# A change to a kernel

A Trainium2 kernel in Tile. Each change is traced through the code before it is run; then its result is given, and at the end why.

## The inputs

From the reference program:

~~~python
D_MODEL = 1024
BATCH = 1
SEQ = 1024
DEPTH = 2
D_MIX = D_MODEL
DN_HEADS = 4
DN_HEAD_DIM = 128
DN_WIDTH = DN_HEADS * DN_HEAD_DIM
DN_CONV = 4
CHUNK = 64
SC_WIDTH = D_MIX - DN_WIDTH
SC_GROUPS = 4
SC_GROUP_DIM = SC_WIDTH // SC_GROUPS
SC_CONV = 3
D_FF = ((8 * D_MODEL + 3 * 256 - 1) // (3 * 256)) * 256
W_IN_COLS = 4 * DN_WIDTH + 2 * DN_HEADS + 3 * SC_WIDTH
EPS = 1e-6
kernel_name = 'hybrid_gdn_shortconv_swiglu'
_drawn_inputs = setup_inputs
def setup_inputs(seed: int = 0) -> dict:
    key = jax.random.key(seed)
    ks = jax.random.split(key, 16)
    f32 = jnp.float32
    def nrm(k, shape, scale):
        return jax.random.normal(k, shape, f32) * scale
    def gain(k, shape):
        return 1.0 + 0.02 * jax.random.normal(k, shape, f32)
    x = nrm(ks[0], (BATCH, SEQ, D_MODEL), 1.0)
    norm1_g = gain(ks[1], (DEPTH, D_MODEL))
    w_in = nrm(ks[2], (DEPTH, D_MODEL, W_IN_COLS), D_MODEL ** -0.5)
    dn_conv_w = nrm(ks[3], (DEPTH, DN_CONV, 3 * DN_WIDTH), DN_CONV ** -0.5)
    dn_a_log = jnp.log(jax.random.uniform(ks[4], (DEPTH, DN_HEADS), f32, 1.0, 16.0))
    dt = jnp.exp(jax.random.uniform(ks[5], (DEPTH, DN_HEADS), f32, math.log(1e-3), math.log(1e-1)))
    dn_dt_bias = dt + jnp.log(-jnp.expm1(-dt))
    dn_norm_g = gain(ks[6], (DEPTH, DN_HEAD_DIM))
    sc_conv_w = nrm(ks[7], (DEPTH, SC_CONV, SC_WIDTH), SC_CONV ** -0.5)
    sc_norm_g = gain(ks[8], (DEPTH, SC_WIDTH))
    w_out = nrm(ks[9], (DEPTH, D_MIX, D_MODEL), D_MIX ** -0.5)
    norm2_g = gain(ks[10], (DEPTH, D_MODEL))
    ffn_w_gate = nrm(ks[11], (DEPTH, D_MODEL, D_FF), D_MODEL ** -0.5)
    ffn_w_up = nrm(ks[12], (DEPTH, D_MODEL, D_FF), D_MODEL ** -0.5)
    ffn_w_down = nrm(ks[13], (DEPTH, D_FF, D_MODEL), D_FF ** -0.5)
    final_norm_g = gain(ks[14], (D_MODEL,))
    return {'x': x, 'norm1_g': norm1_g, 'w_in': w_in, 'dn_conv_w': dn_conv_w,
            'dn_a_log': dn_a_log, 'dn_dt_bias': dn_dt_bias, 'dn_norm_g': dn_norm_g,
            'sc_conv_w': sc_conv_w, 'sc_norm_g': sc_norm_g, 'w_out': w_out,
            'norm2_g': norm2_g, 'ffn_w_gate': ffn_w_gate, 'ffn_w_up': ffn_w_up,
            'ffn_w_down': ffn_w_down, 'final_norm_g': final_norm_g}
def setup_inputs(seed=0):
    import zlib
    import numpy as np
    out = dict(_drawn_inputs(seed))
    spreads = {}
    factors = {'dn_norm_g': 5.197, 'sc_norm_g': 3.296, 'norm2_g': 3.07, 'final_norm_g': 2.871}
    for name, (base, spread) in spreads.items():
        noise = np.random.default_rng([zlib.crc32(name.encode()), seed]).standard_normal(out[name].shape)
        drawn = base * np.exp(spread * noise) if base else spread * noise
        out[name] = __import__('jax').numpy.asarray(drawn.astype(out[name].dtype))
    for name, factor in factors.items():
        out[name] = (out[name] * factor).astype(out[name].dtype)
    return out
~~~

## The kernel

This version passes the check below. Parts that the changes do not touch are left out, as marked.

~~~python
from contextlib import ExitStack
import concourse.bass as bass
import concourse.tile as tile
from concourse import mybir
from concourse.masks import make_identity
from concourse._compat import with_exitstack
F32 = mybir.dt.float32
F32R = mybir.dt.float32r
I32 = mybir.dt.int32
AF = mybir.ActivationFunctionType
ALU = mybir.AluOpType
AX = mybir.AxisListType
PSUM = bass.MemoryType.PSUM
DRAM = bass.MemoryType.DRAM
P = 128
T = 1024
D = 1024
KD = D // P
HALF = 512
NH = 4
NC = T // P
DFF = 2816
# ... lines 23 to 34 stand in the diff
GJ = 3
NG = 3
def dram_ap(t, offset, dims):
    a = t[:]
    return bass.AP(a.tensor, a.offset + offset, dims)
@with_exitstack
def tile_hybrid(ctx, tc, x, norm1_g, w_in, dn_conv_w, dn_a_log, dn_dt_bias, dn_norm_g,
                sc_conv_w, sc_norm_g, w_out, norm2_g, ffn_w_gate, ffn_w_up, ffn_w_down,
                final_norm_g, out):
    nc = tc.nc
    V, S, G, PE = nc.vector, nc.scalar, nc.gpsimd, nc.tensor
    dma = nc.sync.dma_start
    DEPTH = norm1_g.shape[0]
    const = ctx.enter_context(tc.tile_pool(name="const", bufs=1))
    ring = ctx.enter_context(tc.tile_pool(name="ring", bufs=4))
    hpool = ctx.enter_context(tc.tile_pool(name="hpool", bufs=NHB))
    wp = ctx.enter_context(tc.tile_pool(name="wp", bufs=1))
# ... lines 52 to 58 stand in the diff
        if tag == "h":
            return hpool.tile([P, HALF], dt, tag=tag, name=name)
        if tag == "pre":
            t = prep_.tile([P, 16 + HALF], dt, tag=tag, name=name)
            return t[0:shape[0], 0:shape[-1]] if len(shape) == 2 else t[:, 0:HALF].rearrange("p (c i) -> p c i", i=shape[-1])
        return wp.tile(list(shape), dt, tag=tag, bufs=SB[tag], name=name)
    def ps_(tag, name, shape=(P, HALF)):
        return pp.tile(list(shape), F32, tag=tag, bufs=PS[tag], name=name)
    dram = ctx.enter_context(tc.tile_pool(name="dram", bufs=1, space=DRAM))
    ident = const.tile([P, P], F32, name="ident")
    make_identity(nc, ident)
    ones1 = const.tile([P, 1], F32, name="ones1")
    G.memset(ones1, 1.0)
    tri = const.tile([P, P], F32, name="tri")
    G.memset(tri, 1.0)
    G.affine_select(out=tri, in_=tri, compare_op=ALU.is_ge, fill=0.0, base=0,
                    pattern=[[1, P]], channel_multiplier=-1)
# ... lines 76 to 81 left out
    def c_norm1(l, k):
        return cst1[:, l * 8 + k:l * 8 + k + 1]
# ... lines 84 to 95 left out
    xd = dram.tile([P, KD, T], F32, name="xd")
# ... lines 97 to 110 left out
    def rsqrt(xin, shape, name, stream):
# ... lines 112 to 124 left out
        V.scalar_tensor_tensor(y, t, 1.5 * c, y, ALU.add, ALU.mult)
        return y
    def split_w(view, name, kd=KD, w=P, eng=None, tags=None):
        raw = ring.tile([P, kd, w], F32, tag="raw", bufs=3, name=f"raw_{name}")
        dma(raw, view)
        return split_raw(raw, name, eng, tags)
    def split_raw(raw, name, eng=None, tags=None):
        if tags:
            hi, lo = [sb(t, f"{p}_{name}", list(raw.shape), F32R) for t, p in zip(tags, ("hi", "lo"))]
        else:
            hi = ring.tile(list(raw.shape), F32R, tag="whi", bufs=3, name=f"hi_{name}")
            lo = ring.tile(list(raw.shape), F32R, tag="wlo", bufs=3, name=f"lo_{name}")
# ... lines 137 to 147 stand in the diff
        m = sm.tile([P, 4], F32, tag="rr", bufs=2, name=f"rr_{name}")
        V.tensor_scalar(m, ssq, 1.0 / D, EPS, ALU.mult, ALU.add)
        y = sm.tile([P, 4], F32, tag="rowr", bufs=4, name=f"rowr_{name}")
        V.tensor_copy(y, rsqrt(m, [P, 4], name, stream))
        return y
    def make_h(xs, r, gain, bc, name):
        for c in range(4):
            PE.matmul(bc[:, c * P:(c + 1) * P], lhsT=r[:, c:c + 1].broadcast_to([P, P]), rhs=ident,
                      start=True, stop=True)
        res = []
        for k in range(KD):
            hi, lo = hpair(name, k)
            t = sb("z", f"ht_{name}_{k}")
            V.scalar_tensor_tensor(t, xs(k), gain(k), bc, ALU.mult, ALU.mult)
            S.copy(hi, t)
            (G if k % 2 else V).tensor_tensor(lo, t, hi.bitcast(F32), ALU.subtract)
            res.append((hi, lo))
# ... lines 165 to 171 stand in the diff
        key = (l, name)
        if key not in pre_w:
            pre_w[key] = split_w(w_in[l][:, c0:c0 + w].rearrange("(k p) c -> p k c", p=P), name, w=w)
        return pre_w.pop(key)
    def w_in_early(l):
# ... lines 177 to 183 stand in the diff
        def split():
            both = sm.tile([P, KD, 16], F32R, tag="w_ba", bufs=1, name=f"w_ba{l}")
            S.copy(both[:, :, 0:8], raw)
            G.tensor_tensor(both[:, :, 8:16], raw, both[:, :, 0:8].bitcast(F32), ALU.subtract)
            pre_w[l, "ba"] = both
            for t, name, eng in raws:
                pre_w[l, name] = split_raw(t, name, eng)
        return split
    st1 = sb("rr0", "st1", (n_st1, P))
# ... lines 193 to 199 stand in the diff
    dma(st1[0:DEPTH * 8, :], norm1_g.rearrange("l (k p) -> (l k) p", p=P))
    dma(st1[DEPTH * 8:DEPTH * 16, :], norm2_g.rearrange("l (k p) -> (l k) p", p=P))
    dma(st1[DEPTH * 16:, :], dn_conv_w.rearrange("l j (c p) -> (l j c) p", p=P))
    dma(st2[0:DEPTH, :], dn_norm_g)
    dma(st2[DEPTH:DEPTH * 13, :], sc_conv_w.rearrange("l j (c p) -> (l j c) p", p=P))
    dma(st2[DEPTH * 13:DEPTH * 17, :], sc_norm_g.rearrange("l (c p) -> (l c) p", p=P))
    dma(st2[DEPTH * 17:, :], final_norm_g.rearrange("(k p) -> k p", p=P))
    dma(alog, bass.AP(dn_a_log.tensor, dn_a_log.offset, [[0, P], [NH, DEPTH], [1, NH]]))
    dma(dtb, bass.AP(dn_dt_bias.tensor, dn_dt_bias.offset, [[0, P], [NH, DEPTH], [1, NH]]))
    xp = [[None, None] for _ in range(4)]
    for c in range(4):
        for kk in range(2):
            xp[c][kk] = sb(("k", "q")[kk], f"xp_{c}_{kk}")
            dma(xp[c][kk], x[0, HALF + c * P:HALF + (c + 1) * P, kk * HALF:(kk + 1) * HALF])
# ... lines 214 to 227 stand in the diff
    for st, cst, n in ((st1, cst1, n_st1), (st2, cst2, n_st2)):
        ps = ps_("aux", "cps")
        PE.transpose(ps[:, :n], st, ident[:n, :n])
        V.tensor_copy(cst, ps[:, :n])
    split_early()
# ... lines 233 to 254 stand in the diff
    for t in yd + wd:
        dma(full_ap(t), zero)
    for l in range(DEPTH):
        if True:
            w_l = w_in[l]
            hs = [h0, h1]
            sh4 = [P, 4, P]
            def aux(name, shape=(P, HALF)):
                return ps_("aux", name, shape)
            def fx(name, shape=(P, HALF)):
                return ps_("fx", name, shape)
            def bank(tag):
                return lambda name, shape: ps_(tag, name, shape)
            def wcols(c0, n=P):
                return w_l[:, c0:c0 + n].rearrange("(k p) c -> p k c", p=P)
            beta = sm.tile([P, NC, NH], F32, tag="beta", name=f"beta{l}", bufs=1)
            gcum = sm.tile([P, NC, NH], F32, tag="gcum", name=f"gcum{l}", bufs=1)
            neta = sm.tile([P, NC, NH], F32, tag="neta", name=f"neta{l}", bufs=1)
            ngl = sm.tile([P, NC, NH], F32, tag="ngl", name=f"ngl{l}", bufs=1)
            def ba():
# ... lines 275 to 291 left out
                def st(tag):
                    return sm.tile(sh, F32, tag=f"ba_{tag}", bufs=1, name=f"{tag}{nm}")
# ... lines 294 to 298 left out
                y, w, s, s2, p_ = st("y"), st("w"), st("s"), st("e"), st("p")
# ... lines 300 to 307 left out
                for n in (13, 11, 9, 7, 5, 3, 1):
                    V.tensor_tensor(p_, p_, s2, ALU.mult)
                    V.tensor_scalar(p_, p_, 2.0 / n, None, ALU.add)
                V.tensor_tensor(p_, p_, s, ALU.mult)
                V.scalar_tensor_tensor(y, y, 0.0, p_, ALU.max, ALU.add)
                V.scalar_tensor_tensor(y, y, -1.0, alog[:, l:l + 1, :].broadcast_to(sh), ALU.mult, ALU.mult)
                gps = fx(f"gps{nm}")
                PE.matmul(gps[:, :32], lhsT=tri, rhs=y.rearrange("p c h -> p (c h)"), start=True, stop=True)
                V.tensor_copy(gcum, gps[:, :32].rearrange("p (c h) -> p c h", h=NH))
                gtp = fx(f"gtp{nm}", (32, HALF))
                PE.transpose(gtp[:, :P], gcum.rearrange("p c h -> p (c h)"), ident)
                grow = sm.tile([32, P], F32, tag="grow", bufs=1, name=f"grow{nm}")
                V.tensor_copy(grow, gtp[:, :P])
                dma(gd[:], grow)
# ... lines 322 to 330 stand in the diff
                if key not in halos:
                    halos[key] = sm.tile([P, 3], F32, tag=f"halo{key}", bufs=1, name=f"halo{key}_{l}")
                return halos[key]
            def conv_silu(ps, chan, key, half, dst, name):
                halo = halo_of(key)
                pre = sb("pre", f"pre_{name}", (P, 3 + HALF))
                if half == 0:
                    G.memset(pre[:, 0:3], 0.0)
                else:
                    V.tensor_copy(pre[:, 0:3], halo)
                S.copy(pre[:, 3:], ps)
                y = sb("y", f"y_{name}")
                S.activation(y, ps, AF.Copy, scale=c_conv(l, 3, chan))
                if half == 0:
                    V.tensor_copy(halo, pre[:, HALF:HALF + 3])
                for j in range(3):
                    V.scalar_tensor_tensor(y, pre[:, j:j + HALF], c_conv(l, j, chan), y, ALU.mult, ALU.add)
                th = pre[:, 0:HALF]
                S.activation(th, y, AF.Tanh, scale=0.5)
                V.scalar_tensor_tensor(dst, th, 1.0, y, ALU.add, ALU.mult)
            units = {}
            kvq_w = {}
            def kvq(hd, half, ty):
                c0, ch = {"k": (512, 4), "q": (0, 0), "v": (1024, 8)}[ty]
                if (hd, ty) not in kvq_w:
# ... lines 356 to 362 stand in the diff
                sq = sb("sqp", f"sq{nm}", sh4)
                for c in range(4):
                    S.activation(sq[:, c, :], ps[:, c, :], AF.Square, accum_out=dst[:, c:c + 1])
            def transposed(src, nm, bank):
                t = bank(nm, sh4)
                for c in range(4):
                    PE.transpose(t[:, c, :], src[:, c * P:(c + 1) * P], ident)
# ... lines 370 to 398 stand in the diff
                row = sb("row", f"row_{nm}", sh4)
# ... lines 400 to 432 stand in the diff
                ub = sb("ub", f"ub_{l}_{g}", (np_, B, B))
                yb = sb("yb", f"yb_{l}_{g}", (np_, B, B))
                tb = sb("tb", f"tb_{l}_{g}", (np_, B * B // 4))
                for i in range(4):
                    dma(ub[i * 4 * NB:(i + 1) * 4 * NB], diag_ap(ud[i]))
                G.memset(yb, 0.0)
                G.affine_select(out=yb, in_=yb, compare_op=ALU.not_equal, fill=1.0, base=0,
                                pattern=[[1, B], [-1, B]], channel_multiplier=0)
                for j in range(B - 1):
                    r_, n = j + 1, B - 1 - j
                    t = tb[:, :r_ * n].rearrange("p (r n) -> p r n", n=n)
                    V.tensor_tensor(t, yb[:, :r_, j:j + 1].broadcast_to([np_, r_, n]),
# ... lines 445 to 451 left out
            def merge(hd, half, slot):
                nm = f"{l}_{hd}_{half}"
                U = units[hd, half]["U"]
                Y = sb("Y", f"Y_{nm}", sh4)
                X = sb("X", f"X_{nm}", (P, 4, 64))
                dma(X[0:64], dram_ap(wd[slot], 0, [[128, 64], [USZ, 4], [1, 64]]))
                dma(X[64:96, :, 0:32], dram_ap(wd[slot], 64 * 129, [[128, 32], [USZ, 4], [1, 32]]))
                dma(Y, full_ap(yd[slot]))
                rp = aux(f"rp32_{nm}", (P, 4, 32))
                for c in range(4):
                    for o in (0, 64):
                        i0, i1 = slice(o, o + 32), slice(o + 32, o + 64)
                        PE.matmul(rp[i1, c, :], lhsT=U[i0, c, i1], rhs=X[i0, c, 0:32], start=True, stop=True)
# ... lines 465 to 470 stand in the diff
                        i0, i1 = slice(o, o + 32), slice(o + 32, o + 64)
                        PE.matmul(yp[i0, 0, c, :], lhsT=R[i1, c, :], rhs=Y[i1, c, i1], start=True, stop=True)
                    PE.matmul(yp[32:64, 1, c, :], lhsT=Y[32:64, c, 32:64], rhs=R[32:64, c, :],
                              start=True, stop=True)
# ... lines 475 to 485 stand in the diff
                V.tensor_copy(Y[0:64, :, 64:], yp[0:64])
                units[hd, half]["Y"] = Y
            state = {}
# ... lines 489 to 527 stand in the diff
                    sumsq(op[hd], mo[:, i * 4:i * 4 + 4], f"o_{nm}_{i}")
                    V.tensor_tensor(mo[:, i * 4:i * 4 + 4], mo[:, i * 4:i * 4 + 4], units[hd, half]["s2"][:, h4], ALU.mult)
                V.tensor_scalar(mo, mo, 1.0 / P, EPS, ALU.mult, ALU.add)
                ro = rsqrt(mo, [P, 8], f"ro{nm}", "o")
                for i, hd in enumerate(hds):
                    V.scalar_tensor_tensor(mo[:, i * 4:i * 4 + 4], units[hd, half]["s"][:, h4], 0.5, ro[:, i * 4:i * 4 + 4],
                                           ALU.mult, ALU.mult)
                    on = sb("v2", f"on_{nm}_{i}", sh4)
# ... lines 536 to 541 stand in the diff
                th = sb("pre", f"th_{nm}")
                S.activation(th, ps, AF.Tanh, scale=0.5)
# ... lines 544 to 553 stand in the diff
            def sconv(g):
                w = [split_w(wcols(c0 + g * P), f"{t}sc{l}_{g}") for t, c0 in (("c", 2568), ("h", 3080), ("b", 2056))]
                for half in range(2):
                    nm = f"sc{l}_{g}_{half}"
                    pre = sb("pre", f"pre_{nm}", (P, 3 + HALF))
                    halo = halo_of(f"s{g}")
                    if half == 0:
                        G.memset(pre[:, 0:2], 0.0)
                    else:
                        V.tensor_copy(pre[:, 0:2], halo[:, 0:2])
                    m = pre[:, 2:2 + HALF]
                    S.copy(m, proj(w[0], half, f"c{nm}"))
                    V.tensor_tensor(m, proj(w[1], half, f"h{nm}"), m, ALU.mult)
                    if half == 0:
                        V.tensor_copy(halo[:, 0:2], pre[:, HALF:HALF + 2])
                    y = sb("y", f"y_{nm}")
                    S.activation(y, m, AF.Copy, scale=c_sconv(l, 2, g))
                    for j in range(2):
# ... lines 572 to 578 stand in the diff
                V.tensor_scalar(m, m, 1.0 / P, EPS, ALU.mult, ALU.add)
                r = rsqrt(m, [P, 32], f"r_{nm}", "s")
                rp = fx(f"rt_{nm}", (32, HALF))
                PE.transpose(rp[:, :P], r, ident)
# ... lines 583 to 632 stand in the diff
                if d == 0:
                    S.activation(acc[0], src, AF.Square)
                    return
                sq = sb("z", f"sq_{name}")
                S.activation(sq, src, AF.Square)
                if d + 1 < KD:
                    V.tensor_tensor(acc[0], acc[0], sq, ALU.add)
                else:
                    acc.append(sq)
            def psx(name, shape=(P, HALF)):
                return ps_("fx", name, shape)
# ... lines 644 to 649 left out
            def split(src, tags, name, eng=V):
                res = []
                for tag, p in zip(tags, ("hi", "lo")):
                    nm = f"{p}_{name}"
                    res.append(hpool.tile([P, HALF], F32R, tag="h", name=nm) if tag == "h"
# ... lines 655 to 658 left out
            B = {q: [] for q in QORD}
            cnt = [0, 0, 0]
            class Weights:
# ... lines 662 to 666 left out
                def load(self, i):
                    self.m.append(ring.tile([P, 2 * self.nj, P], F32, tag="raw", bufs=3, name=f"m{i}_{self.name}"))
                    dma(self.m[i], self.view(i))
                def split(self, src, n, qs):
                    hi = ring.tile([P, n * self.nj, P], F32R, tag="whi", bufs=3, name=f"hi{qs[0]}_{self.name}")
                    lo = ring.tile([P, n * self.nj, P], F32R, tag="wlo", bufs=3, name=f"lo{qs[0]}_{self.name}")
# ... lines 673 to 680 left out
                def parts(self):
                    self.load(1)
                    m = self.m
                    s = sb(("yb", "ub")[cnt[0] % 2], f"s_{self.name}", (P, 2 * self.nj, P))
# ... lines 685 to 687 left out
                    s1, s2 = [s.rearrange("p (j s) c -> p s j c", s=2)[:, i] for i in range(2)]
# ... lines 689 to 730 left out
                            V.tensor_tensor(self.u2, ps["P7"], self.u2, ALU.add)
# ... lines 732 to 748 left out
            for half in range(2):
                nm = f"{l}_{half}"
                for i, k in enumerate(korder):
                    oh, ol = hpair(f"o{nm}", i)
                    ot = sb("q", f"ot_{nm}_{k}")
                    dma(ot, od[k][half][:])
                    if k >= 4:
                        rb = sb("kdec", f"rb_{nm}_{k}")
# ... lines 757 to 835 left out
                    G.tensor_tensor(st["P7"], b22, b12, ALU.subtract)
                    G.tensor_tensor(st["P4"], b21, st["P6"], ALU.subtract)
# ... lines 838 to 872 left out
            xT = [[None] * KD, [None] * KD]
# ... lines 874 to 916 left out
            def end(half, acc):
                nonlocal h0, h1
                r = stats(acc[half], f"n1_{l + 1}_{half}")
                if not last_layer:
# ... lines 921 to 928 left out
                    else:
                        h1 = h
                    return
                for c in range(4):
                    ts_ = slice(half * HALF + c * P, half * HALF + (c + 1) * P)
                    tl = slice(c * P, (c + 1) * P)
                    xt = ring.tile([P, D], F32, tag="raw", bufs=3, name=f"xo_{half}_{c}")
# ... lines 936 to 970 left out
def kernel(**inputs):
# ... lines 972 to 977 left out
    arrays, args = {}, []
    for name in _INS:
        a = _np.ascontiguousarray(inputs[name])
        arrays[f"in_{name}_dram"] = a
        args.append(nc.dram_tensor(f"in_{name}_dram", a.shape, _mybir.dt.from_np(a.dtype), kind="ExternalInput").ap())
    for i, (shape, dtype) in enumerate(_OUTS):
        dt = _mybir.dt.from_np(_np.dtype(dtype))
        args.append(nc.dram_tensor(f"out_{i}_dram", shape, dt, kind="ExternalOutput").ap())
# ... lines 986 to 990 left out
~~~

## The check

Each version is built for the chip and then run in the instruction-level simulator with its race detector on. The run must end, and the outputs must be finite and agree with the reference within bounds. A version can fail by a data race, a semaphore race, a deadlock, NaN or inf, wrong values, a read of memory that it has not written, or a refusal by the build. The simulator fills memory that was never written with NaN and refuses most reads of bytes that still belong to an earlier tile. Tile gives a tile its slot at its first write; tiles of one tag take their slots in the order in which the code first writes them, while other ready work may be reordered; a deadlock over slots is found when the kernel is built. The race detector takes semaphore waits and drains, with what follows from them, as order. Queue order serves between TensorE's matmuls and transposes, except in the row-tile case below; on another engine it does not order a compute instruction's write after an earlier compute instruction's read, whatever the distance. It also counts as data races, when nothing orders them, two engines on one PSUM bank and 32-partition quadrant, reads included; two matmuls from different row tiles of one tiling mode into one bank and quadrant; and two Pool instructions in which different Q7 cores both read or both write the same 16 partitions, the cores being counted from each operand's start partition. A wait on an engine's compute instruction covers its earlier compute instructions. Most reads of SBUF or PSUM bytes last written under another tensor's name are refused, padding included.

## Change 1, to the kernel above

~~~diff
--- before.py
+++ after.py
@@ -23,12 +23,13 @@
 NF = DFF // P
 EPS = 1e-6
 BASE = 32
+LAG, TOK_LAG, SC_LAG, INV_LAG, GATE_LAG = 6, 36, 30, 110, 10
 NHB = 32
 QORD = ("P1", "P6", "P5", "P2", "P7", "P3", "P4")
 ADDS = {"P1": (0,), "P6": (), "P5": (1, 3), "P2": (0,), "P7": (2, 3), "P3": (1,), "P4": (2,)}
 BANKS = ("ch0", "ch1", "o0", "o1", "mm", "mm", "aux", "fx")
 BT = {"P1": [("h", "h")] * 4, "P2": [("h", "h")] * 4, "P6": [("h", "h")] * 4, "P5": [("h", "h")] * 4,
-      "P7": [("k", "q")] * 4, "P3": [("kdec", "v2")] * 4, "P4": [("U", "Y"), ("U", "Y"), ("row", "A"), ("v", "A")]}
+      "P7": [("k", "q")] * 4, "P3": [("kdec", "v2")] * 4, "P4": [("U", "Y"), ("U", "Y"), ("row", "A"), ("row", "A")]}
 BT2 = {"P1": [("h", "h")] * 3, "P5": [("h", "h")] * 3, "P2": [("h", "h")] * 3, "P6": [("h", "h")] * 3,
        "P7": [("k", "q")] * 3, "P3": [("kdec", "v2")] * 3, "P4": [("k", "q"), ("kdec", "v2"), ("h", "h")]}
 STG = ("pre", "h", "pre", "h", "pre", "h")
@@ -52,7 +53,7 @@
     prep_ = ctx.enter_context(tc.tile_pool(name="prep", bufs=3))
     sm = ctx.enter_context(tc.tile_pool(name="sm", bufs=2))
     pp = ctx.enter_context(tc.tile_pool(name="pp", bufs=1, space=PSUM))
-    SB = {"y": 2, "z": 4, "k": 4, "v": 1, "q": 4, "row": 1, "eta": 1, "sqp": 1, "kdec": 4, "v2": 4, "U": 4, "A": 4,
+    SB = {"y": 2, "z": 4, "k": 4, "q": 4, "row": 2, "eta": 1, "sqp": 1, "kdec": 4, "v2": 4, "U": 4, "A": 4,
           "Y": 4, "ub": 1, "yb": 1, "tb": 1, "X": 1, "R": 2, "rr0": 1, "rr1": 1, "vn0": 1, "vn1": 1, "St": 6}
     PS = {"mm": 2, "fx": 1, "aux": 1, "ch0": 1, "ch1": 1, "o0": 1, "o1": 1}
     def sb(tag, name, shape=(P, HALF), dt=F32):
@@ -137,11 +138,13 @@
         S.copy(hi, raw)
         (eng or V).tensor_tensor(lo, raw, hi.bitcast(F32), ALU.subtract)
         return hi, lo
-    def mm3(ps, w, m, n):
+    last_mm = [None]
+    def mm3(ps, w, m, n, tick=None):
         for k in range(n):
-            PE.matmul(ps, lhsT=w(k)[0], rhs=m(k)[0], start=k == 0, stop=False)
-            PE.matmul(ps, lhsT=w(k)[0], rhs=m(k)[1], start=False, stop=False)
-            PE.matmul(ps, lhsT=w(k)[1], rhs=m(k)[0], start=False, stop=k == n - 1)
+            for i, j in ((0, 0), (0, 1), (1, 0)):
+                last_mm[0] = PE.matmul(ps, lhsT=w(k)[i], rhs=m(k)[j], start=k + i + j == 0, stop=k + i == n).ins
+                if tick:
+                    tick()
     def hpair(name, k):
         return [hpool.tile([P, HALF], F32R, tag="h", name=f"h{p}_{name}_{k}") for p in ("hi", "lo")]
     def row_r(ssq, name, stream="n"):
@@ -165,7 +168,7 @@
         return res
     def wsl(w):
         return lambda k: (w[0][:, k, :], w[1][:, k, :])
-    XT0 = ["U"] * 4 + ["row", "eta", "v", "sqp"]
+    XT0 = ["U"] * 4 + ["row", "eta", "row", "sqp"]
     XT1 = ["Y"] * 4 + ["A"] * 4
     pre_w = {}
     def w_in_tile(l, c0, name, w=P):
@@ -177,7 +180,7 @@
         raw = sm.tile([P, KD, 8], F32, tag="ba_raw", bufs=1, name=f"raw_ba{l}")
         dma(raw, w_in[l][:, 2048:2056].rearrange("(k p) c -> p k c", p=P))
         raws = []
-        for c0, name, eng in ((512, f"k{l}_0", G), (0, f"q{l}_0", G)):
+        for c0, name, eng in ((512, f"k{l}_0", G), (0, f"q{l}_0", G), (1024, f"v{l}_0", G)):
             t = ring.tile([P, KD, P], F32, tag="raw", bufs=3, name=f"raw_{name}")
             dma(t, w_in[l][:, c0:c0 + P].rearrange("(k p) c -> p k c", p=P))
             raws.append((t, name, eng))
@@ -193,7 +196,8 @@
     st2 = sb("rr1", "st2", (n_st2, P))
     xts = []
     for c in range(4):
-        xt = ring.tile([P, D], F32, tag="raw", bufs=3, name=f"xt_{c}") if c < 3 else sb("ub", f"xt_{c}", (P, D))
+        xt = sb(("ub", "yb")[c], f"xt_{c}", (P, D)) if c < 2 else \
+            ring.tile([P, D], F32, tag=("whi", "wlo")[c - 2], bufs=3, name=f"xt_{c}")
         dma(xt, x[0, c * P:(c + 1) * P, :])
         xts.append(xt)
     split_early = w_in_early(0)
@@ -214,14 +218,17 @@
     XTB = ("ch0", "ch1", "o0", "o1")
     xT = [[sb(XT0[k], f"xT0_{k}") for k in range(KD)], [sb(XT1[k], f"xT1_{k}") for k in range(KD)]]
     ss = sm.tile([P, 4], F32, tag="ss0", name="ss0")
+    s2x = sm.tile([P, 4, 2], F32, tag="ss1", bufs=1, name="ss1_0")
     for c, xt in enumerate(xts):
-        sq = sb("yb", f"sq0_{c}", (P, D))
-        S.activation(sq, xt, AF.Square, accum_out=ss[:, c:c + 1])
+        for kk in range(2):
+            sq = sb("v2", f"sq0_{c}_{kk}")
+            S.activation(sq, xt[:, kk * HALF:(kk + 1) * HALF], AF.Square, accum_out=s2x[:, c, kk:kk + 1])
         for kk in range(2):
             ps = ps_(XTB[(c * 2 + kk) % 4], f"xtp_{c}_{kk}", (P, 4, P))
             for k in range(4):
                 PE.transpose(ps[:, k, :], xt[:, (kk * 4 + k) * P:(kk * 4 + k + 1) * P], ident)
             if c == 3 and kk == 0:
+                V.tensor_tensor(ss, s2x[:, :, 0], s2x[:, :, 1], ALU.add)
                 r = row_r(ss, "n1_0_0")
             for k in range(4):
                 V.tensor_copy(xT[0][kk * 4 + k][:, c * P:(c + 1) * P], ps[:, k, :])
@@ -233,22 +240,25 @@
     h0 = make_h(lambda k: xT[0][k], r, lambda k: c_norm1(0, k), ps_("fx", "bc_n1_0_0"), "n1_0_0")
     for k in range(KD):
         dma(xd[:, k, 0:HALF], xT[0][k])
-    s2x = sm.tile([P, 4, 2], F32, tag="ss1", bufs=1, name="ss1_1")
-    for c in range(4):
-        for kk in range(2):
-            sq = sb("z", f"sq1_{c}_{kk}")
-            S.activation(sq, xp[c][kk], AF.Square, accum_out=s2x[:, c, kk:kk + 1])
-            ps = ps_(XTB[(c * 2 + kk) % 4], f"xtp1_{c}_{kk}", (P, 4, P))
-            for k in range(4):
-                PE.transpose(ps[:, k, :], xp[c][kk][:, k * P:(k + 1) * P], ident)
-            for k in range(4):
-                S.copy(xT[1][kk * 4 + k][:, c * P:(c + 1) * P], ps[:, k, :])
-    ss = sm.tile([P, 4], F32, tag="ss0", name="ss0_1")
-    V.tensor_tensor(ss, s2x[:, :, 0], s2x[:, :, 1], ALU.add)
-    r = row_r(ss, "n1_0_1")
-    h1 = make_h(lambda k: xT[1][k], r, lambda k: c_norm1(0, k), ps_("fx", "bc_n1_0_1"), "n1_0_1")
-    for k in range(KD):
-        dma(xd[:, k, HALF:], xT[1][k])
+    def x_half1():
+        s2x = sm.tile([P, 4, 2], F32, tag="ss1", bufs=1, name="ss1_1")
+        for c in range(4):
+            for kk in range(2):
+                sq = sb("v2", f"sq1_{c}_{kk}")
+                S.activation(sq, xp[c][kk], AF.Square, accum_out=s2x[:, c, kk:kk + 1])
+                ps = ps_(XTB[(c * 2 + kk) % 4], f"xtp1_{c}_{kk}", (P, 4, P))
+                for k in range(4):
+                    PE.transpose(ps[:, k, :], xp[c][kk][:, k * P:(k + 1) * P], ident)
+                for k in range(4):
+                    S.copy(xT[1][kk * 4 + k][:, c * P:(c + 1) * P], ps[:, k, :])
+        ss = sm.tile([P, 4], F32, tag="ss0", name="ss0_1")
+        V.tensor_tensor(ss, s2x[:, :, 0], s2x[:, :, 1], ALU.add)
+        r = row_r(ss, "n1_0_1")
+        h = make_h(lambda k: xT[1][k], r, lambda k: c_norm1(0, k), ps_("fx", "bc_n1_0_1"), "n1_0_1")
+        for k in range(KD):
+            dma(xd[:, k, HALF:], xT[1][k])
+        return h
+    h1 = None
     S.activation(alog, alog, AF.Exp)
     zero = sb("kdec", "zero", (P, 4, P))
     G.memset(zero, 0.0)
@@ -322,9 +332,26 @@
                 V.tensor_scalar(ngl, gcum, -1.0, None, ALU.mult)
                 S.activation(neta, gcum, AF.Exp)
                 V.tensor_scalar(neta, neta, -1.0, None, ALU.mult)
+            jobs = []
+            def spawn(gen, lag=0):
+                jobs.append([lag, gen])
+            def move(job):
+                with tc.issue_after(last_mm[0]):
+                    try:
+                        job[0] = next(job[1])
+                    except StopIteration:
+                        jobs.remove(job)
+            def tick():
+                for job in list(jobs):
+                    job[0] -= 1
+                    if job[0] <= 0:
+                        move(job)
+            def drain():
+                while jobs:
+                    move(min(jobs, key=lambda j: j[0]))
             def proj(w, half, name):
                 ps = ps_("mm", f"ps_{name}")
-                mm3(ps, wsl(w), lambda k: hs[half][k], KD)
+                mm3(ps, wsl(w), lambda k: hs[half][k], KD, tick)
                 return ps
             halos = {}
             def halo_of(key):
@@ -356,7 +383,7 @@
                     kvq_w[hd, ty] = w_in_tile(l, c0 + hd * P, f"{ty}{l}_{hd}")
                 nm = f"{ty}{l}_{hd}_{half}"
                 ps = proj(kvq_w[hd, ty], half, nm)
-                dst = sb(ty, f"{ty}T_{nm}")
+                dst = sb({"v": "z"}.get(ty, ty), f"{ty}T_{nm}")
                 conv_silu(ps, ch + hd, f"c{ty}{hd}", half, dst, nm)
                 units.setdefault((hd, half), {})[ty] = dst
             def sumsq(ps, dst, nm):
@@ -370,29 +397,38 @@
                 return t
             def s8(tag, nm, bufs=2, n=8):
                 return sm.tile([P, n], F32, tag=f"d_{tag}", bufs=bufs, name=f"{tag}_{nm}")
+            def key_tok(hd, half):
+                nm = f"{l}_{hd}_{half}"
+                u, ss = units[hd, half], stat(hd)["ss"]
+                ktok = transposed(u["k"], f"ktok_{nm}", aux)
+                u["kdec"] = sb("kdec", f"kdec_{nm}", sh4)
+                S.copy(u["kdec"], ktok)
+                sumsq(ktok, ss[:, half * 4:half * 4 + 4], f"k_{nm}")
+            def query_tok(hd, half):
+                nm = f"{l}_{hd}_{half}"
+                qtok = transposed(units[hd, half]["q"], f"qtok_{nm}", fx)
+                sumsq(qtok, stat(hd)["ss"][:, 8 + half * 4:12 + half * 4], f"q_{nm}")
+            stats_of = {}
+            def stat(hd):
+                if hd not in stats_of:
+                    nm = f"{l}_{hd}"
+                    stats_of[hd] = {"ss": s8("ss", nm, 2, 16), "gl": s8("gl", nm, 3)}
+                return stats_of[hd]
             def head_stats(hd):
-                nm = f"{l}_{hd}"
-                ss = s8("ss", nm, 2, 16)
-                for half in range(2):
-                    u = units[hd, half]
-                    ktok = transposed(u["k"], f"ktok_{nm}_{half}", aux)
-                    u["kdec"] = sb("kdec", f"kdec_{nm}_{half}", sh4)
-                    S.copy(u["kdec"], ktok)
-                    sumsq(ktok, ss[:, half * 4:half * 4 + 4], f"k_{nm}_{half}")
-                    qtok = transposed(u["q"], f"qtok_{nm}_{half}", bank("ch0"))
-                    sumsq(qtok, ss[:, 8 + half * 4:12 + half * 4], f"q_{nm}_{half}")
+                nm, d = f"{l}_{hd}", stat(hd)
+                ss = d["ss"]
                 V.tensor_scalar(ss, ss, 4 * EPS, None, ALU.add)
                 r = rsqrt(ss, [P, 16], f"r_{nm}", "kq")
                 irk, c2, s_, s2_ = s8("irk", nm), s8("c2", nm), s8("s", nm, 3), s8("s2", nm, 3)
-                V.tensor_tensor(irk, ss[:, 0:8], r[:, 0:8], ALU.mult)
                 V.tensor_tensor(c2, beta[:, :, hd], r[:, 0:8], ALU.mult)
                 V.tensor_tensor(c2, c2, r[:, 0:8], ALU.mult)
+                V.tensor_tensor(irk, ss[:, 0:8], r[:, 0:8], ALU.mult)
                 V.tensor_scalar(s_, r[:, 8:16], 128.0 ** -0.5, None, ALU.mult)
                 V.tensor_tensor(s2_, s_, s_, ALU.mult)
-                gl = s8("gl", nm, 3)
+                d.update(irk=irk, c2=c2, s=s_, s2=s2_)
                 for half in range(2):
-                    units[hd, half].update(irk=irk, c2=c2, s=s_, s2=s2_, gl=gl)
-            def prep(hd, half, slot):
+                    units[hd, half].update(d)
+            def decay(hd, half):
                 nm = f"{l}_{hd}_{half}"
                 u = units[hd, half]
                 h4 = slice(half * 4, half * 4 + 4)
@@ -400,33 +436,43 @@
                 dma(row, dram_ap(gd, (half * 16 + hd) * P, [[0, P], [NH * P, 4], [1, P]]))
                 eta = sb("eta", f"eta_{nm}", sh4)
                 S.activation(eta, row, AF.Exp)
-                V.tensor_copy(u["gl"][:, h4], eta[:, :, P - 1])
-                kd = s8("kd", nm, 2, 4)
+                V.tensor_copy(stat(hd)["gl"][:, h4], eta[:, :, P - 1])
+                kd = s8("kd", nm, 4, 4)
                 V.tensor_tensor(kd, row[:, :, P - 1], gcum[:, h4, hd], ALU.subtract)
                 S.activation(kd, kd, AF.Exp)
-                c2 = u["c2"][:, h4]
-                V.tensor_tensor(kd, kd, c2, ALU.mult)
                 G.affine_select(out=row, in_=row, compare_op=ALU.is_ge, fill=-1e30, base=0,
                                 pattern=[[0, 4], [1, P]], channel_multiplier=-1)
                 for c in range(4):
                     S.activation(row[:, c, :], row[:, c, :], AF.Exp, bias=ngl[:, half * 4 + c, hd:hd + 1])
-                G.tensor_tensor(row, row, c2.unsqueeze(2).broadcast_to(sh4), ALU.mult)
-                V.tensor_tensor(u["kdec"], u["kdec"], kd.unsqueeze(2).broadcast_to(sh4), ALU.mult)
-                vtok = transposed(u["v"], f"vtok_{nm}", bank("ch1"))
-                v2 = sb("v2", f"v2_{nm}", sh4)
-                V.scalar_tensor_tensor(v2, vtok, 0.5, u["irk"][:, h4].unsqueeze(2).broadcast_to(sh4),
-                                       ALU.mult, ALU.mult)
+                u.update(row=row, eta=eta, kd=kd)
+            def gram(hd, half, slot):
+                nm = f"{l}_{hd}_{half}"
+                u = units[hd, half]
+                h4 = slice(half * 4, half * 4 + 4)
+                row, c2 = u["row"], u["c2"][:, h4]
+                V.tensor_tensor(row, row, c2.unsqueeze(2).broadcast_to(sh4), ALU.mult)
                 U = sb("U", f"U_{nm}", sh4)
                 A = sb("A", f"A_{nm}", sh4)
                 for src, dst in (("k", U), ("q", A)):
-                    gp = ps_({"k": "o0", "q": "o1"}[src], f"g{src}_{nm}", sh4)
+                    gp = ps_({"k": "aux", "q": "fx"}[src], f"g{src}_{nm}", sh4)
                     for c in range(4):
                         cs = slice(c * P, (c + 1) * P)
                         PE.matmul(gp[:, c, :], lhsT=u["k"][:, cs], rhs=u[src][:, cs], start=True, stop=True)
                     V.tensor_tensor(dst, gp, row, ALU.mult)
-                G.tensor_tensor(u["q"], u["q"], eta.rearrange("p c i -> p (c i)"), ALU.mult)
                 dma(full_ap(ud[slot]), U)
-                u.update(U=U, A=A, v2=v2)
+                G.tensor_tensor(u["q"], u["q"], u["eta"].rearrange("p c i -> p (c i)"), ALU.mult)
+                V.tensor_tensor(u["kd"], u["kd"], c2, ALU.mult)
+                V.tensor_tensor(u["kdec"], u["kdec"], u["kd"].unsqueeze(2).broadcast_to(sh4), ALU.mult)
+                u.update(U=U, A=A)
+            def value_tok(hd, half):
+                nm = f"{l}_{hd}_{half}"
+                u = units[hd, half]
+                h4 = slice(half * 4, half * 4 + 4)
+                vtok = transposed(u["v"], f"vtok_{nm}", aux)
+                v2 = sb("v2", f"v2_{nm}", sh4)
+                V.scalar_tensor_tensor(v2, vtok, 0.5, u["irk"][:, h4].unsqueeze(2).broadcast_to(sh4),
+                                       ALU.mult, ALU.mult)
+                u["v2"] = v2
             def invert(g):
                 B = BASE
                 np_ = 4 * 4 * NB
@@ -465,6 +511,7 @@
                 R = sb("R", f"R32_{nm}", (P, 4, 32))
                 for o in (32, 96):
                     S.activation(R[o:o + 32], rp[o:o + 32], AF.Copy, scale=-1.0)
+                yield LAG
                 yp = aux(f"yp32_{nm}", (P, 2, 4, 32))
                 for c in range(4):
                     for o in (0, 64):
@@ -475,11 +522,13 @@
                 V.tensor_copy(X[32:64, :, 0:32], yp[32:64, 1, :, :])
                 for o in (0, 64):
                     V.tensor_copy(Y[o:o + 32, :, o + 32:o + 64], yp[o:o + 32, 0, :, :])
+                yield LAG
                 rp = aux(f"rp64_{nm}", (P, 4, 64))
                 for c in range(4):
                     PE.matmul(rp[64:, c, :], lhsT=U[0:64, c, 64:], rhs=X[0:64, c, :], start=True, stop=True)
                 R = sb("R", f"R64_{nm}", (P, 4, 64))
                 S.activation(R[64:], rp[64:], AF.Copy, scale=-1.0)
+                yield LAG
                 yp = aux(f"yp64_{nm}", (P, 4, 64))
                 for c in range(4):
                     PE.matmul(yp[0:64, c, :], lhsT=R[64:, c, :], rhs=Y[64:, c, 64:], start=True, stop=True)
@@ -489,39 +538,47 @@
             def chain(g, half):
                 hds = (2 * g, 2 * g + 1)
                 op = {hd: ps_(f"o{hd % 2}", f"op_{l}_{hd}_{half}", sh4) for hd in hds}
+                def chp(hd, n, c):
+                    return ps_(f"ch{hd % 2}", f"{n}_{l}_{hd}_{half}_{c}", (P, P))
                 for c in range(4):
                     first = half == 0 and c == 0
                     last = half == 1 and c == 3
                     cs = slice(c * P, (c + 1) * P)
+                    rr, vn = {}, {}
                     for hd in hds:
-                        u, nm, St = units[hd, half], f"{l}_{hd}_{half}_{c}", state.get(hd)
-                        def chp(n):
-                            return ps_(f"ch{hd % 2}", f"{n}_{nm}", (P, P))
+                        u = units[hd, half]
                         if first:
-                            rr = u["v2"][:, c, :]
-                        else:
-                            cp = chp("kS")
-                            PE.matmul(cp, lhsT=u["k"][:, cs], rhs=St, start=True, stop=True)
-                            rr = sb(f"rr{hd % 2}", f"rr_{nm}", (P, P))
-                            V.scalar_tensor_tensor(rr, cp, neta[:, half * 4 + c, hd:hd + 1], u["v2"][:, c, :],
-                                                   ALU.mult, ALU.add)
-                        cp = chp("TR")
-                        PE.matmul(cp, lhsT=u["Y"][:, c, :], rhs=rr, start=True, stop=True)
-                        vn = sb(f"vn{hd % 2}", f"vn_{nm}", (P, P))
-                        S.copy(vn, cp)
+                            rr[hd] = u["v2"][:, c, :]
+                            continue
+                        cp = chp(hd, "kS", c)
+                        PE.matmul(cp, lhsT=u["k"][:, cs], rhs=state[hd], start=True, stop=True)
+                        rr[hd] = sb(f"rr{hd % 2}", f"rr_{l}_{hd}_{half}_{c}", (P, P))
+                        V.scalar_tensor_tensor(rr[hd], cp, neta[:, half * 4 + c, hd:hd + 1], u["v2"][:, c, :],
+                                               ALU.mult, ALU.add)
+                        PE.matmul(op[hd][:, c, :], lhsT=u["q"][:, cs], rhs=state[hd], start=True, stop=False)
+                    if not first:
+                        yield LAG
+                    for hd in hds:
+                        cp = chp(hd, "TR", c)
+                        PE.matmul(cp, lhsT=units[hd, half]["Y"][:, c, :], rhs=rr[hd], start=True, stop=True)
+                        vn[hd] = sb(f"vn{hd % 2}", f"vn_{l}_{hd}_{half}_{c}", (P, P))
+                        S.copy(vn[hd], cp)
+                    yield LAG
+                    for hd in hds:
+                        u = units[hd, half]
                         if not last:
-                            cp = chp("SU")
-                            PE.matmul(cp, lhsT=u["kdec"][:, c, :], rhs=vn, start=True, stop=True)
-                            Sn = sb("St", f"S_{nm}", (P, P))
+                            cp = chp(hd, "SU", c)
+                            PE.matmul(cp, lhsT=u["kdec"][:, c, :], rhs=vn[hd], start=True, stop=True)
+                            Sn = sb("St", f"S_{l}_{hd}_{half}_{c}", (P, P))
                             if first:
                                 V.tensor_copy(Sn, cp)
                             else:
-                                V.scalar_tensor_tensor(Sn, St, u["gl"][:, half * 4 + c:half * 4 + c + 1], cp,
+                                V.scalar_tensor_tensor(Sn, state[hd], u["gl"][:, half * 4 + c:half * 4 + c + 1], cp,
                                                        ALU.mult, ALU.add)
                             state[hd] = Sn
-                        if not first:
-                            PE.matmul(op[hd][:, c, :], lhsT=u["q"][:, cs], rhs=St, start=True, stop=False)
-                        PE.matmul(op[hd][:, c, :], lhsT=u["A"][:, c, :], rhs=vn, start=first, stop=True)
+                        PE.matmul(op[hd][:, c, :], lhsT=u["A"][:, c, :], rhs=vn[hd], start=first, stop=True)
+                    if not last:
+                        yield LAG
                 nm, h4 = f"{l}_{g}_{half}", slice(half * 4, half * 4 + 4)
                 mo = s8("mo", nm)
                 for i, hd in enumerate(hds):
@@ -536,6 +593,9 @@
                     for c in range(4):
                         S.activation(on[:, c, :], op[hd][:, c, :], AF.Copy, scale=mo[:, i * 4 + c:i * 4 + c + 1])
                     units[hd, half]["on"] = on
+                yield GATE_LAG
+                for hd in hds:
+                    gate(hd, half)
             def zproj(hd, half, w):
                 nm = f"z{l}_{hd}_{half}"
                 ps = proj(w, half, nm)
@@ -544,10 +604,14 @@
                 z = sb("z", f"z_{nm}")
                 V.scalar_tensor_tensor(z, th, 1.0, ps, ALU.add, ALU.mult)
                 units[hd, half]["z"] = z
+                gate(hd, half)
             def gate(hd, half):
                 u = units[hd, half]
+                if "on" not in u or "z" not in u or "gated" in u:
+                    return
+                u["gated"] = True
                 z = u["z"]
-                ot = transposed(u["on"].rearrange("p c i -> p (c i)"), f"ot_{l}_{hd}_{half}", bank(f"ch{hd % 2}"))
+                ot = transposed(u["on"].rearrange("p c i -> p (c i)"), f"ot_{l}_{hd}_{half}", aux)
                 V.tensor_tensor(z, ot.rearrange("p c i -> p (c i)"), z, ALU.mult)
                 dma(od[hd][half][:], z)
             sc_m = sm.tile([P, 4, NC], F32, tag="s_m", bufs=1, name=f"m_sc{l}")
@@ -572,7 +636,10 @@
                         V.scalar_tensor_tensor(y, pre[:, j:j + HALF], c_sconv(l, j, g), y, ALU.mult, ALU.add)
                     V.tensor_tensor(y, proj(w[2], half, f"b{nm}"), y, ALU.mult)
                     dma(od[4 + g][half][:], y)
-                    sumsq(transposed(y, f"sp_{nm}", fx), sc_m[:, g, half * 4:half * 4 + 4], f"_{nm}")
+                    def stats_job(y=y, half=half, nm=nm):
+                        sumsq(transposed(y, f"sp_{nm}", fx), sc_m[:, g, half * 4:half * 4 + 4], f"_{nm}")
+                        yield from ()
+                    spawn(stats_job(), SC_LAG)
             def sc_norm():
                 nm = f"sc{l}"
                 m = sc_m.rearrange("p g c -> p (g c)")
@@ -583,50 +650,62 @@
                 rrow = sm.tile([32, P], F32, tag="grow", bufs=1, name=f"rrow_{nm}")
                 V.tensor_copy(rrow, rp[:, :P])
                 dma(rd[:], rrow)
-            for g in range(2):
-                slots = {}
-                for hd in (2 * g, 2 * g + 1):
-                    if hd == 0:
-                        for ty in "kqv":
-                            kvq(hd, 0, ty)
+            def call(fn, *args):
+                fn(*args)
+                yield from ()
+            def head(hd, group):
+                order = [(ty, half) for half in range(2) for ty in "kqv"] if hd == 0 else \
+                    [(ty, half) for ty in "kqv" for half in range(2)]
+                for ty, half in order:
+                    if hd == 0 and (ty, half) == ("k", 1):
+                        if l == 0:
+                            hs[1] = x_half1()
                         ba()
-                        for ty in "kq":
-                            kvq(hd, 1, ty)
-                    else:
-                        for ty in "kq":
-                            for half in range(2):
-                                kvq(hd, half, ty)
+                        decay(0, 0)
+                    if ty == "v" and hd + half > 0:
+                        decay(hd, half)
+                    kvq(hd, half, ty)
+                    if ty == "k":
+                        spawn(call(key_tok, hd, half), TOK_LAG)
+                    elif ty == "q":
+                        spawn(call(query_tok, hd, half), TOK_LAG)
+                def finish():
                     head_stats(hd)
+                    yield 12
                     for half in range(2):
-                        if (hd, half) != (0, 0):
-                            kvq(hd, half, "v")
-                        slots[hd, half] = len(slots)
-                        prep(hd, half, slots[hd, half])
+                        gram(hd, half, (hd % 2) * 2 + half)
+                        value_tok(hd, half)
+                        yield 24
+                    if group is not None:
+                        spawn(group, 0)
+                spawn(finish(), TOK_LAG)
+            def group(g):
+                yield 12
                 invert(g)
+                yield INV_LAG
                 for half in range(2):
                     for hd in (2 * g, 2 * g + 1):
-                        merge(hd, half, slots[hd, half])
+                        yield from merge(hd, half, (hd % 2) * 2 + half)
+                    yield LAG
+                    yield from chain(g, half)
+            head(0, None)
+            head(1, group(0))
+            for hd in range(2):
+                w = split_w(wcols(1536 + hd * P), f"z{l}_{hd}")
                 for half in range(2):
-                    chain(g, half)
-                if g == 0:
-                    for hd in range(2):
-                        w = split_w(wcols(1536 + hd * P), f"z{l}_{hd}")
-                        for half in range(2):
-                            zproj(hd, half, w)
-                    for half in range(2):
-                        for hd in range(2):
-                            gate(hd, half)
-                    sconv(0)
+                    zproj(hd, half, w)
+            sconv(0)
+            head(2, None)
+            head(3, group(1))
             for g in range(1, 4):
                 sconv(g)
-            sc_norm()
             w = [split_w(wcols(1536 + hd * P), f"z{l}_{hd}") for hd in (2, 3)]
             for half in range(2):
                 for i in range(2):
                     zproj(2 + i, half, w[i])
-            for half in range(2):
-                for i in range(2):
-                    gate(2 + i, half)
+                    if half + i == 0:
+                        sc_norm()
+            drain()
         if True:
             last_layer = l + 1 == DEPTH
             def accum_sq(acc, src, d, name):
~~~

### Trace

1. The diff, hunk by hunk.
 - Constants: five lags are added, and the second `v` of `BT["P4"]` becomes `row`.
 - `SB`: tag `v` (1 slot) goes, and `row` goes from 1 to 2.
 - `mm3`: one loop of three matmuls per k, `last_mm`, and a `tick` after each.
 - `XT0`: `v` becomes a second `row`. `w_in_early` also loads v weights into `raw`.
 - Start: `xt` tiles move to `ub`, `yb`, `whi`, `wlo`; squares go to `v2`; the second half becomes `x_half1`, run in layer 0 only.
 - `jobs`, `spawn`, `move`, `tick`, `drain`: generators advanced between projection matmuls.
 - Values live in `z`; head work is split into `key_tok`, `query_tok`, `decay`, `gram`, `value_tok`, on banks `aux` and `fx`.
 - `merge` and `chain` yield; `gate` runs when both operands exist and uses `aux`.
 - `sconv`: its `sumsq` into `sc_m` becomes a spawned job with `SC_LAG`.
 - Driver: `head`, `group`, and a moved `sc_norm()`.

2. `mm3` flags. For k=0 the sums `k + i + j` are 0, 1, 1, so only the first matmul has `start`. `stop=k + i == n` holds with n=8 only at k=7, i=1, the last one. Both agree with the old code. One projection gives 8 × 3 = 24 ticks. Jobs interleaved inside an accumulation write other bank tags, so its `mm` bank is not cleared by another `start`; the Trainium skill's PSUM page says such a clear covers only the written bank and quadrants.

3. Can `x_half1` deadlock with head 0? The eight `xp` tiles fill all four `k` and all four `q` slots, and `kvq(0, 0, "k")` now stands ahead of their readers. Its final write waits for a `k` slot. The k conv and the q conv hold both `y` slots, so the v conv keeps one `mm` bank. `x_half1` squares into `v2`, transposes through `ch0`, `ch1`, `o0`, `o1` and copies into `Y` and `A`. None of those wait on the blocked convs, so `xp[0][0]` is released and k proceeds. `make_h` there needs `z` after v's `z`, and v needs only a `y`. The chain is acyclic.

4. Is `eta`, with one slot, a cycle? `decay(0,0)` and `decay(0,1)` are both written ahead of `gram(0,0)`, which reads the first `eta`. The second `eta` waits for `u["q"] * u["eta"]` of `gram(0,0)`. That gram needs `c2`, `row` of half 0, k and q; `head_stats` needs the two token jobs of each half. Nothing there reads the second `eta`, so the wait ends. `row` has two slots: head 1's k0, k1, q0, q1 give 96 ticks, while `gram(0,0)` and `gram(0,1)` are traced at 48 and 72, ahead of `decay(1,0)`.

5. The `kdec`, `k` and `aux` knot for heads 2 and 3, counted from the end of `head(1)`.
 - `finish` runs at 36, 48, 72 and 96. `group(0)` starts at 97, inverts at 109, merges half 0 from 219 to 255, and chains from 261. The c=3 `kS` falls at 309 and its `SU` at 321; outputs come at 327, gates at 337.
 - Head 2 begins at 240. `key_tok(2,0)` is traced at 264 + 36 = 300 and takes `aux`. It waits for `k(2,0)`, freed by 309, and for a `kdec`, freed by 321. No step between uses `aux`, and the half-1 merges begin at 337. `key_tok(2,1)` at 324 follows too.
 - The c=3 `kS` matmuls carry an edge to matmul 309, in the q(2,0) projection. That projection has an `mm` bank, since both k convs fit in `y` and `pre`.
 - Half 1 has its c=3 `kS` at 433, and `key_tok(3,0)` is traced at 444. The knot does not close.

6. `z` and `v2`. Four zproj tiles fill `z` at 96. The gates at 337 free two, and v(2,0) and v(2,1) are written at 360 and 384. Gates at 455 free the rest ahead of 504. `on` at 327 takes the `v2` slots freed at 309. No tag starves here.

7. The delayed statistics. `sconv` writes `sc_m` only through

 `sumsq(transposed(y, f"sp_{nm}", fx), sc_m[:, g, half * 4:half * 4 + 4], f"_{nm}")`

 inside `stats_job`, spawned with `SC_LAG` = 30. First trip, g=0, half 0: the spawn is at 168 and the job runs at 198, during half 1. Middle trip, g=1, half 1: spawned at 672, it runs at 702 inside g=2. Last trip, g=3, half 1: the projections end at 960, so the job is due at 990.

8. Who calls `sc_norm` next? After the sconvs, `zproj(2, 0, w[0])` runs one projection, ticks 961 to 984, and then `if half + i == 0: sc_norm()`. The job's counter is 30 − 24 = 6 at that point. It moves only on the sixth matmul of `zproj(3, 0, ...)`. Could something else move it sooner? `drain()` comes after the loop, `gate` moves no jobs, and `split_w` has no tick. So the code reaches `sc_norm` with the statistics of group 3, half 1 not yet traced.

9. What `sc_norm` then reads. `m = sc_m.rearrange("p g c -> p (g c)")` covers 32 columns, and `V.tensor_scalar(m, m, 1.0 / P, EPS, ...)` reads and overwrites all of them. Columns 28 to 31 are `sc_m[:, 3, 4:8]`, whose only writer is the job at 990. Could an initial write cover them? `sc_m` is made by `sm.tile([P, 4, NC], F32, tag="s_m", bufs=1, ...)`, directly followed by `def sconv`; no memset stands between, and the printed body of `sc_norm` begins with this read. Tile's dependencies follow the traced order, so the later `sumsq` becomes a write after the read and is held behind it. In layer 0 tag `s_m` has one slot with no earlier tenant, so those bytes were never written.

10. Follow-up. The simulator's fill there is NaN, which would go through `rsqrt`, the transpose into `rp`, `rrow` and `rd`. The stray statistics land in `sc_m` afterwards with no reader.

11. Remaining places. The `row`/`v` swaps in `XT0` and `BT["P4"]` match the two `row` slots, and SBUF exchanges one slot for another of the same 2 KiB. `gate`'s `"gated"` guard prevents a second run. Where layer 1's early `split()` falls relative to the FFN's `raw` loads lies in left-out lines.

12. Weighing. The slot chains traced in steps 3 to 6 end, so the build is expected to finish. The read in step 9 is certain on every schedule: 24 ticks stand between the last spawn and `sc_norm`, against a lag of 30. It should be met in layer 0, as a read of four never-written columns of `sc_m`; the NaN it brings would be the consequence, so a report as NaN is the near alternative. The forecast is a failure by reading unwritten memory.

Verdict before the run: it reads memory that it has not written, or goes out of bounds (chance of passing: 4 in 100).

### Result

The version read memory that it had not written, or went out of bounds.

~~~text
RuntimeError: Attempt to read data for sbuf tensor m_sc0_458 (id: 98) accessed memory that's partially uninitialized
~~~

## Trying a fix

Steps 8 and 9 found this. `m_sc0_458` is the layer 0 `sc_m`; "partially uninitialized" fits columns 28 to 31, whose `sumsq` job is due 30 ticks after its spawn while `sc_norm()` comes after 24. Calling it after `drain()` guarantees every statistics job is traced first.

~~~diff
--- before.py
+++ after.py
@@ -704,7 +704,6 @@
                 for i in range(2):
                     zproj(2 + i, half, w[i])
-                    if half + i == 0:
-                        sc_norm()
             drain()
+            sc_norm()
         if True:
             last_layer = l + 1 == DEPTH
~~~

After `drain()` the job list is empty, so all 32 columns of `sc_m` have their `sumsq` traced before the read, in both layers and whatever the lag. No tile or slot is added, and `rd` is still written ahead of the output stage. By the trace's count the last statistics job, the last user of `fx` before `sc_norm`, runs at 990, so `fx` is free. The remaining risk is a second fault that the build did not show, such as a race among the interleaved jobs or in left-out lines. Chance of passing: 80 in 100.

The patched version passed the check.

The pass confirms that this order removes the read, and no further fault showed in the check; the patched version was not run on a chip. The patch cures the fault: every `sumsq` is traced before the read. It gives up the place of `sc_norm()` among the z projections and is later than the statistics alone need: by the tick count the last job runs at 990 and `zproj(3, 0, ...)` ends at 1008, so a call there would also follow every `sumsq`, though it would rest on the lags. By the same count `drain()` finds no job left at 1056; it makes the order hold whatever the lags. The printed lines show no other place to mend.

## Why change 1 failed

The deciding rule is in the code and the task's check: a generator body issues its instructions only when it is moved, and most reads of unwritten bytes, this one among them, are refused. Before the change `sumsq` ran inside `sconv`, so `sc_norm` always followed it.

A chip would be harmed (not run): by the code, the scales for those columns would come from stale SBUF, with the true sums written after the read.

The trace in hindsight. The forecast was right. Steps 8 and 9 decided it, and they hold. The tick times recount correctly: 990 for the last job, 984 for the call. Step 1 slips on one detail that decides nothing: `BT["P4"]` held a single `v`, not a second one. The message settles the tensor and the layer; it reports the read itself, not the NaN path of step 10. Since the build finished, the slot doubts of steps 3 to 6 are settled as no deadlock in this version. Step 11 left the place of layer 1's `split()` open, resting on left-out lines; the pass of the patched version removes that doubt as far as the check goes.

To carry over. When inline producers become jobs delayed by a tick count, count the ticks between the last spawn and every consumer still called directly; if they are fewer than the lag and no `drain()` stands between, the consumer is traced before its producer.
